# A change to a kernel

A Trainium2 kernel in raw Bass. Each change is traced through the code before it is run; then its result is given, and at the end why.

## The inputs

From the reference program:

~~~python
D_MODEL = 1024
BATCH = 1
SEQ = 256
DEPTH = 2
CHUNK = 64
N_EVEN = (DEPTH + 1) // 2
N_ODD = DEPTH // 2
EPS = 1e-6
NEG_INF = -1e30
HEAD_DIM = 64
A_HEADS = 8
A_KV_HEADS = 2
A_GROUP = A_HEADS // A_KV_HEADS
A_WINDOW = 128
A_WIN_CHUNKS = A_WINDOW // CHUNK
B_HEADS = 8
B_LEFT_CHUNKS = 8
B_MAX_REL = 256
A_Q_W = A_HEADS * HEAD_DIM
A_KV_W = A_KV_HEADS * HEAD_DIM
B_W = B_HEADS * HEAD_DIM
IN_W = A_Q_W + 2 * A_KV_W + 3 * B_W
IN_SPLITS = [A_Q_W, A_Q_W + A_KV_W, A_Q_W + 2 * A_KV_W, A_Q_W + 2 * A_KV_W + B_W, A_Q_W + 2 * A_KV_W + 2 * B_W]
MIX_W = A_Q_W + B_W
C_HEADS = 16
C_Q_LORA = 384
C_KV_LORA = 256
C_NOPE = 64
C_ROPE = 32
C_QK = C_NOPE + C_ROPE
C_V = 64
ROPE_THETA = 10000.0
Q_BLOCK = 128
D_FF = 2816
N_EXPERTS = 8
TOP_K = 2
EXPERT_FF = 3584
kernel_name = "hybrid_chunk_causal_swa_u2_mla_moe"
~~~

The reference program's inputs, by name, type and shape:

~~~text
x: float32 [1, 256, 1024]
ev_attn_norm: float32 [1, 1024]
ev_w_in: float32 [1, 1024, 2304]
ev_a_q_norm: float32 [1, 64]
ev_a_k_norm: float32 [1, 64]
ev_a_sinks: float32 [1, 8]
ev_b_q_norm: float32 [1, 64]
ev_b_k_norm: float32 [1, 64]
ev_b_rel_bias: float32 [1, 8, 513]
ev_w_out: float32 [1, 1024, 1024]
ev_ffn_norm: float32 [1, 1024]
ev_w_gate: float32 [1, 1024, 2816]
ev_w_up: float32 [1, 1024, 2816]
ev_w_down: float32 [1, 2816, 1024]
od_attn_norm: float32 [1, 1024]
od_w_dq: float32 [1, 1024, 384]
od_q_a_norm: float32 [1, 384]
od_w_uq: float32 [1, 384, 1536]
od_w_dkv: float32 [1, 1024, 288]
od_kv_a_norm: float32 [1, 256]
od_w_ukv: float32 [1, 256, 2048]
od_q_norm: float32 [1, 96]
od_k_norm: float32 [1, 96]
od_w_o: float32 [1, 1024, 1024]
od_ffn_norm: float32 [1, 1024]
od_router: float32 [1, 1024, 8]
od_e_gate: float32 [1, 8, 1024, 3584]
od_e_up: float32 [1, 8, 1024, 3584]
od_e_down: float32 [1, 8, 3584, 1024]
~~~

## The kernel

This version passes the check below. Parts that the changes do not touch are left out, as marked.

~~~python
from contextlib import ExitStack
import numpy as np
import concourse.bass as bass
from concourse import mybir
ALU = mybir.AluOpType
ACT = mybir.ActivationFunctionType
AX = mybir.AxisListType
F32 = mybir.dt.float32
F32R = mybir.dt.float32r
I32 = mybir.dt.int32
U32 = mybir.dt.uint32
P = 128
D = 1024
KD = D // P
SEQ = 256
TB = SEQ // P
# ... lines 17 to 21 left out
A_HEADS, A_KV, B_HEADS = 8, 2, 8
# ... lines 23 to 28 left out
N_EXP = 8
# ... lines 30 to 36 left out
NW = 512
RING = 7
PIECE = KD * NW
SPLITS = 4
QUARTER = PIECE // 4
LEAD = SPLITS
E_PLACES = 7 * (0, 1, 2, 3, 4) + (0, 1, 2, 3) + 9 * (0, 1, 2, 3, 4)
AHEAD = 4
HEADS0 = A_HEADS + B_HEADS
# ... lines 46 to 49 left out
E_PIECE = RING * PIECE // E_RING
# ... lines 51 to 73 left out
O_ORDER = ((0, 0), (0, 2), (0, 4), (1, 0), (0, 6), (1, 2), (1, 4), (1, 6))
O_AFTER = 2
O_TILES = {9: (0,), 12: (1,), 15: (2,), 16: (3,), 17: (4,), 18: (5,), 19: (6,), 20: (7,)}
# ... lines 77 to 79 left out
C_ID, C_TRI, C_IOTA, C_DIST, C_MASK, C_ROT = 0, 128, 256, 384, 768, 1152
C_TOK = C_ROT + TB * 2 * C_ROPE
C_ALL = C_TOK + TB
G_FWD = {0: 0, 1: KD, 2: 2 * KD, 3: 3 * KD}
# ... lines 84 to 86 left out
G_AK, G_BQ, G_BK, G_CQ, G_CK = (G_AQ + i for i in range(1, 6))
G_ALL = G_CK + 1
# ... lines 89 to 105 left out
    for b, at, keys in ((0, 0, P), (1, P, 2 * P)):
# ... lines 107 to 120 left out
def plan(w):
    pieces, quarters = [], []
    def add(stage, src, nk, n, place, kind="", c=0):
# ... lines 124 to 127 left out
        pieces.append(dict(stage=stage, src=src, nk=nk, n=n, place=place, kind=kind, c=c, per=per,
                           q0=first, q1=len(quarters)))
    def cols(ap, c0, n):
# ... lines 131 to 149 left out
    for j, (stage, src, nk, n) in enumerate(small):
# ... lines 151 to 154 left out
        at = [first + i for i, (c, _) in enumerate(O_ORDER) if c == j]
        pieces.append(dict(stage="o", src=cols(w["w_o"], j * NW, NW), nk=KD, n=NW, place=3 + j, kind="", c=j, per=2,
                           q0=at[0], q1=at[-1] + 1))
# ... lines 158 to 189 left out
def trunk(nc, a, out):
# ... lines 191 to 194 left out
    pieces, quarters = plan(weights)
# ... lines 196 to 203 left out
    with ExitStack() as ctx:
        def sb(name, shape, dt=F32):
            return ctx.enter_context(nc.sbuf_tensor(name, shape, dt))
        def sem(name):
            return ctx.enter_context(nc.semaphore(name))
        ring = sb("ring", [P, RING, PIECE])
        beside = sb("beside", [P, E_PIECE])
        w_hi = sb("w_hi", [P, SPLITS, QUARTER], F32R)
        w_lo = sb("w_lo", [P, SPLITS, QUARTER], F32R)
        flat = sb("flat", [P, 2 * TB * D])
        xres = flat[:, 0:TB * D].rearrange("p (t d) -> p t d", t=TB)
        h = sb("h", [P, TB, D])
        hT_hi = sb("hT_hi", [P, KD, SEQ], F32R)
        hT_lo = sb("hT_lo", [P, KD, SEQ], F32R)
        aT_hi = sb("aT_hi", [P, 5, SEQ], F32R)
        aT_lo = sb("aT_lo", [P, 5, SEQ], F32R)
# ... lines 220 to 224 left out
        g_cols = sb("g_cols", [P, G_ALL])
# ... lines 226 to 239 left out
        ident = cst[:, C_ID:C_ID + P]
        NORM = 66
# ... lines 242 to 249 left out
        acf = act_t[:, :, :].rearrange("p t n -> p (t n)")
# ... lines 251 to 277 left out
        bank = [ctx.enter_context(nc.psum_tensor(f"bank{i}", [P, NW], F32)) for i in range(8)]
# ... lines 279 to 284 left out
        lo_ready = sem("lo_ready")
        quarter_used = sem("quarter_used")
# ... lines 287 to 300 left out
        h_ready = sem("h_ready")
        first_hot = sem("first_hot")
        weighed = sem("weighed")
        hT_turned = sem("hT_turned")
        hT_hi_ready = sem("hT_hi_ready")
        hT_lo_ready = sem("hT_lo_ready")
        copied_act = sem("copied_act")
        copied_dve = sem("copied_dve")
        x_added = sem("x_added")
# ... lines 310 to 328 left out
        first_half = sem("first_half")
# ... lines 330 to 336 left out
        o_lo = sem("o_lo")
# ... lines 338 to 422 left out
        def o_bank(j, t):
            return bank[4 - 4 * j + t]
        first_o = pieces[stage_pieces("o")[0]]["q0"]
# ... lines 426 to 440 left out
        e_hi_at = [w_hi[:, p, :].rearrange("p (a n) -> p a n", a=8) for p in range(SPLITS)]
        e_hi_at += [hT_hi[:, :, CAP:2 * CAP]]
        e_lo_at = [w_lo[:, p, :].rearrange("p (a n) -> p a n", a=8) for p in range(SPLITS)]
        e_lo_at += [hT_lo[:, :, CAP:2 * CAP]]
        eT_hi = aT_hi[:, :, :].rearrange("p a n -> p (a n)")
        eT_lo = aT_lo[:, :, :].rearrange("p a n -> p (a n)")
# ... lines 447 to 456 left out
        spread = ones[:, :].rearrange("p (t j e) -> p t j e", t=TB, j=N_EXP)
        h_rows = nc.dram_tensor("h_rows", (SEQ, D), F32, kind="Internal").ap()
# ... lines 459 to 467 stand in the diff
        route_ready = sem("route_ready")
        gain_row_loaded = sem("gain_row_loaded")
# ... lines 470 to 478 left out
        e_once = sem("e_once")
# ... lines 480 to 502 left out
        X_ADDS = {0: 0, 1: 4, 2: 8, 3: 12}
# ... lines 504 to 524 left out
        def _(sp):
            def load_rows(which):
# ... lines 527 to 531 left out
                else:
                    sp.dma_start(sinks[:, :], a["ev_a_sinks"].to_broadcast([P, A_HEADS])).then_inc(rows_loaded, 16)
                    sp.dma_start(gq[:, :], a["od_q_norm"].to_broadcast([P, C_QK])).then_inc(rows_loaded, 16)
                    sp.dma_start(gk[:, :], a["od_k_norm"].to_broadcast([P, C_QK])).then_inc(rows_loaded, 16)
            sp.dma_start(cst[:, 0:C_TRI], const[:, 0:C_TRI]).then_inc(consts_loaded, 16)
            for half in range(2):
                cols = slice(half * NW, (half + 1) * NW)
# ... lines 539 to 543 left out
            for n, p in enumerate(pieces):
# ... lines 545 to 557 left out
                if before:
                    sp.wait_ge(lo_ready, pieces[before[-1]]["q1"])
                if p["stage"] == "ffn" and p["place"] >= 5 and all(pieces[m]["stage"] != "ffn" for m in before):
                    sp.wait_ge(pv_done, HEADS0)
# ... lines 562 to 573 left out
            for i in range(E_PIECES):
                if i < E_RING:
                    under = {i * E_PIECE // PIECE, ((i + 1) * E_PIECE - 1) // PIECE}
                    sp.wait_ge(lo_ready, max(p["q1"] for p in pieces if p["place"] in under))
                    if 5 in under or 6 in under:
                        sp.wait_ge(pv_done, HEADS)
                else:
                    sp.wait_ge(lo_ready, split_of_piece(i - E_RING))
                load(0, i, e_ring(i), e_arrived[i % E_RING])
                if i == E_RING - 1:
                    sp.wait_ge(x_added, X_ADDS[3])
                    sp.dma_start(out[0].rearrange("(t p) d -> p t d", p=P), xres[:, :, :]).then_inc(x_stored, 16)
            def load_narrow(s):
                e = sp.value_load(ids[0:1, bass.ds(upto(s, 2, 1), 1)], min_val=0, max_val=N_EXP - 1)
                for i in range(E_PIECES):
# ... lines 589 to 591 left out
                    if i < E_RING:
                        sp.wait_ge(lo_ready, upto(s, EQ, split_of_piece(E_PIECES - E_RING + i)))
                    elif is_beside(s, i - E_RING):
                        sp.wait_ge(lo_ready, split_of_piece(E_PIECES - E_RING))
# ... lines 596 to 598 left out
            def load_wide(s):
                e = sp.value_load(ids[0:1, bass.ds(upto(s, 2, 2), 1)], min_val=0, max_val=N_EXP - 1)
                for i in range(E_PIECES):
                    if i < E_RING:
                        sp.wait_ge(n_used, upto(s, E_PIECES, E_PIECES - E_RING + i + 1))
                    else:
                        sp.wait_ge(lo_ready, upto(s, EQ, EQ + split_of_piece(i - E_RING)))
# ... lines 606 to 615 left out
                load_wide((u, PLAIN))
            load_narrow((last, 0))
            sp.wait_ge(x_stored, 16)
# ... lines 619 to 653 stand in the diff
            tri = cst[:, C_TRI:C_TRI + P]
            pe.matmul(bank[5][:, 0:8], tri, mask(0), start=True, stop=True)
            pe.matmul(bank[5][:, 8:16], ones[:, :], mask(0), start=True, stop=False)
# ... lines 657 to 663 stand in the diff
                for k in range(KD):
                    for t in range(TB):
                        mm = pe.matmul(bank[1 + k // 4 * 2][:, (k % 4) * P:(k % 4 + 1) * P],
# ... lines 667 to 673 left out
            def turn_rows():
                for k in range(KD):
                    mm = pe.transpose(bank[1 + k // 4 * 2][:, (k % 4) * P:(k % 4 + 1) * P],
                                      he[:, k * P:(k + 1) * P], ident)
# ... lines 678 to 681 left out
            def quarter(s, n):
                pe.wait_ge(lo_ready, upto(s, EQ, NQ + n + 1))
# ... lines 684 to 692 left out
                mm.then_inc(quarter_used, 1)
# ... lines 694 to 801 left out
        def _(pe):
            normed = {stage_pieces(s)[0]: n for n, s in enumerate(("in", "ffn", "dq"))}
            def three(dst, hi, lo, whi, wlo, first, final):
                pe.matmul(dst, hi, whi, start=first, stop=False)
                pe.matmul(dst, lo, whi, start=False, stop=False)
                return pe.matmul(dst, hi, wlo, start=False, stop=final)
            def product(q, dst, s_hi, s_lo, ks=None):
                n, k0, kn = quarters[q]
                p = pieces[n]
                pe.wait_ge(lo_ready, q + 1)
                if n in normed:
                    pe.wait_ge(hT_lo_ready, KD * normed[n] + k0 + kn)
                for k in ks or range(k0, k0 + kn):
                    for o in range(0, p["n"], NW):
# ... lines 816 to 821 left out
                        if q in ROW_ENDS and o == 0 and k + 1 == k0 + kn:
                            mm.then_inc(first_half, 1)
                if ks is None or k0 + kn - 1 in ks:
                    mm.then_inc(quarter_used, 1)
                return mm
            def flags(p, k):
                if p["kind"] == "rows":
                    return k == 0 and p["c"] == 0, k == p["nk"] - 1 and p["c"] == 1
                if p["kind"] != "down":
                    return k == 0, k == p["nk"] - 1
                lastc = max(x["c"] for x in pieces if x["kind"] == "down")
                return k == 0 and p["c"] == 0, k == p["nk"] - 1 and p["c"] == lastc
# ... lines 834 to 837 left out
            def turn_norm(n, banks=range(4)):
                for b in banks:
                    if n == 0:
                        pe.wait_ge(x_loaded[b // 2], 16)
                    else:
                        pe.wait_ge(x_added, X_ADDS[n] - 2 * TB + TB * (b // 2 + 1))
                    for kk in range(2):
                        for t in range(TB):
                            k = 2 * b + kk
                            at = kk * SEQ + t * P
                            mm = pe.transpose(norm_bank(n, b)[:, at:at + P], xres[:, t, k * P:(k + 1) * P], ident)
                    mm.then_inc(hT_turned, 1)
            def turn_latents(ks, src, of):
                pe.wait_ge(copied_act, of["na"])
                pe.wait_ge(copied_dve, of["nd"])
                for k in ks:
                    for t in range(TB):
                        mm = pe.transpose(lat_at(k)[:, t * P:(t + 1) * P],
                                          src[:, t, (k - ks[0]) * P:(k - ks[0] + 1) * P], ident)
                mm.then_inc(lat_turned, 1)
            def o_tile(n):
                j, k0 = O_ORDER[n // 2]
                k = k0 + n % 2
                if k == 0:
                    pe.wait_ge(copied_act, lin[stage_lin("ukv")[-1][0]]["na"])
# ... lines 863 to 868 stand in the diff
                        prev = lin[i - 2]
                        pe.wait_ge(copied_act, prev["na"])
                        pe.wait_ge(copied_dve, prev["nd"])
                    p = pieces[c["piece"]]
                    for q in range(p["q0"], p["q1"]):
# ... lines 874 to 876 left out
                        if stage == "uq" and c["j"] == 0 and q == p["q1"] - 1:
                            turn_latents(range(3, 5), lkv, lin[i - 1])
            def keys_values(first, last):
                projection("ukv", lambda k, t: aT_hi[:, 3 + k, t * P:(t + 1) * P],
                           lambda k, t: aT_lo[:, 3 + k, t * P:(t + 1) * P], first, last)
            def in_quarter(q):
                i = quarters[q][0]
                if i >= 2 and quarters[q][1] == 0:
# ... lines 885 to 887 left out
            def out_quarter(q):
                n, k0, _ = quarters[q]
# ... lines 890 to 893 left out
                pe.wait_ge(o_lo, max(ORDER0.index(2 * k), ORDER0.index(2 * k + 1)) + 1)
# ... lines 895 to 897 left out
            def heads0():
# ... lines 899 to 910 left out
                for i in range(STEPS0):
# ... lines 912 to 928 left out
                    if 0 <= n < HEADS0 and n % 2:
                        pe.wait_ge(pT_ready, n + 1)
                        if n >= 3:
                            pe.wait_ge(o_lo, n - 1)
# ... lines 933 to 960 left out
            def attention(g0, g1):
                for i in range(g0, g1 + 5):
                    if i < g1:
                        qs, ks, _, w = sources(i)
                        if i >= HEADS0:
                            pe.wait_ge(k_ready, i - HEADS0 + 1)
# ... lines 967 to 995 left out
                    if g0 <= j < g1 and j % 2:
                        pe.wait_ge(pT_ready, j + 1)
                        if j >= 3:
                            pe.wait_ge(o_lo, j - 1)
# ... lines 1000 to 1041 left out
            def idle_matmuls(n):
                for _ in range(n):
                    pe.matmul(bank[6][:, 0:P], ones[:, :], ones[:, :], start=True, stop=True)
# ... lines 1045 to 1048 left out
            pe.transpose(bank[7][:, 0:G_ALL], g_rows, ident[0:G_ALL, 0:G_ALL]).then_inc(gains_turned, 1)
            idle_matmuls(3)
            turn_norm(0, (0, 1))
            idle_matmuls(6)
# ... lines 1053 to 1060 left out
            projection("dq", sT(hT_hi), sT(hT_lo))
            projection("dkv", sT(hT_hi), sT(hT_lo))
            pe.wait_ge(lat_lo, 3)
            projection("uq", sT(aT_hi), sT(aT_lo))
            pe.wait_ge(lat_lo, 5)
# ... lines 1066 to 1082 stand in the diff
                for t in range(TB):
# ... lines 1084 to 1095 stand in the diff
                act.wait_ge(quarter_used, NQ - (NQ - 1 - q) % SPLITS)
                act.activation(e_hi_at[q], eights(e_quarter(q)), ACT.Copy)\
# ... lines 1098 to 1111 stand in the diff
                                   bias=ss[:, 2 + t:3 + t], scale=1.0 / D)
            o.then_inc(norm_sqrt, 1)
            act.activation(rt[:, 0:1], eps[:, 0:1], ACT.Exp)
            for q in range(AHEAD - 2, AHEAD):
                first_split(q)
            act.wait_ge(h_ready, 2)
# ... lines 1118 to 1120 left out
            for t in range(TB):
                o = act.activation(route[:, 13, t:t + 1], route[:, 12, t:t + 1], ACT.Exp,
                                   scale=rinv[:, NORM + t:NORM + t + 1])
            o.then_inc(e_once, 1)
            def take_gathered(first):
                for m in range(2):
                    act.wait_ge(rows_turned, first + m)
                    act.activation(hT_hi[:, 4 * m:4 * m + 4, 0:CAP],
                                   bank[1 + 2 * m][:, :].rearrange("p (a n) -> p a n", a=4), ACT.Copy)\
# ... lines 1130 to 1132 left out
            def split(s, n):
# ... lines 1134 to 1137 left out
                act.wait_ge(quarter_used, upto(s, EQ, NQ + same_place_before(n) + 1))
                act.activation(e_hi_at[place_of(n)], eights(e_quarter(n)), ACT.Copy).then_inc(hi_ready, 1)
            def next_pair_taken(s, slot):
                act.wait_ge(y_ready, upto(s, 2, slot + 1))
                act.wait_ge(idx_ready, upto(s, 2, slot + 2))
                act.activation(cur_pair, next_pair, ACT.Copy).then_inc(gate_taken, 1)
            def wide(s):
# ... lines 1145 to 1149 left out
                for n in range(EQ):
                    if n + AHEAD < EQ:
                        split(s, n + AHEAD)
                    if n == 4 and opening(s):
                        act.wait_ge(idx_ready, 1)
                        act.activation(cur_pair, next_pair, ACT.Copy).then_inc(gate_taken, 1)
                    ended = ended_banks("gate", n)
                    if ended:
                        act.wait_ge(quarter_used, upto(s, EQ, NQ + n + 1))
# ... lines 1159 to 1170 left out
                act.wait_ge(quarter_used, upto(s, EQ, NQ + EQ))
                act.wait_ge(gate_taken, upto(s, 2, 1))
                act.wait_ge(idx_taken, upto(s, 2, 1))
                for half in range(2):
                    o = act.activation(ye[:, half * NW:(half + 1) * NW], bank[D_BANK[half]][:, :], ACT.Copy,
                                       scale=gate_cur)
                o.then_inc(y_ready, 1)
                next_pair_taken(s, 0)
            def narrow(s, after):
                act.wait_ge(gate_taken, upto(s, 2, 2))
                for b, (at, n) in enumerate(N_BLOCKS):
# ... lines 1182 to 1185 left out
                    act.activation(n_act[:, at:at + n], bank[b][:, 0:n], ACT.Silu, scale=rinv_cur).then_inc(n_silu, 1)
                for g, (first, tiles) in enumerate(N_TURNS):
                    act.wait_ge(n_turned, upto(s, 4, g + 1))
                    act.activation(n_actT[:, first * P:(first + tiles) * P], bank[N_T_BANK[g % 2]][:, 0:tiles * P],
                                   ACT.Copy).then_inc(n_actT_ready, 1)
# ... lines 1191 to 1197 left out
                act.activation(ye[:, 0:NW], bank[N_D_BANK][:, :], ACT.Copy, scale=gate_cur).then_inc(y_ready, 1)
# ... lines 1199 to 1214 left out
        def _(act):
# ... lines 1216 to 1221 left out
            def split_to(q1):
                while split[0] < min(q1, NQ):
                    q = split[0]
                    n, k0, kn = quarters[q]
# ... lines 1226 to 1234 left out
                    if q >= SPLITS:
                        act.wait_ge(quarter_used, q - SPLITS + 1)
# ... lines 1237 to 1241 left out
            def square_sums(n):
# ... lines 1243 to 1246 left out
                else:
                    act.wait_ge(x_added, X_ADDS[n])
# ... lines 1249 to 1251 left out
                act.activation(rt[:, NORM:NORM + TB], ss[:, NORM:NORM + TB], ACT.Sqrt, bias=eps[:, 0:1],
                               scale=1.0 / D).then_inc(norm_sqrt, 1)
            def norm(n):
# ... lines 1255 to 1259 left out
                for k in range(KD):
# ... lines 1261 to 1268 left out
                    act.activation(hT_hi[:, k, :], bank[k // 2][:, (k % 2) * SEQ:(k % 2 + 1) * SEQ], ACT.Copy,
                                   scale=g_cols[:, G_FWD[n] + k:G_FWD[n] + k + 1]).then_inc(hT_hi_ready, 1)
# ... lines 1271 to 1274 left out
            def projection(stage, then=None):
                for i, c in stage_lin(stage):
# ... lines 1277 to 1279 left out
                    if not c["add"]:
                        act.wait_ge(quarter_used, p["q1"])
                        scale = 1.0
                        if stage in FACTOR:
                            col, ready, n = FACTOR[stage]
                            act.wait_ge(ready, n)
                            scale = rinv[:, col:col + 1]
# ... lines 1287 to 1314 left out
            def heads0():
                act.wait_ge(rows_loaded, 48)
                for i in range(STEPS0):
                    for u in (0, 1) if i == 0 else ():
# ... lines 1319 to 1321 left out
                        if turns_k(u):
                            o = act.activation(kT_of(u), src[:, SEQ:2 * SEQ], ACT.Copy,
                                               scale=g_cols[:, G_AK:G_AK + 1])
# ... lines 1325 to 1342 left out
                    if i in TURN_STEP:
# ... lines 1344 to 1348 left out
                        else:
                            act.activation(qT0[:, u % 2, :], bank[0][:, 0:SEQ], ACT.Copy,
                                           scale=g_cols[:, G_BQ:G_BQ + 1])
                            act.activation(kT_of(u), bank[0][:, SEQ:2 * SEQ], ACT.Copy,
                                           scale=g_cols[:, G_BK:G_BK + 1]).then_inc(qkT_ready, 2)
# ... lines 1354 to 1412 left out
            def ffn():
                for n in stage_pieces("ffn"):
# ... lines 1415 to 1420 left out
                    if p["kind"] == "gate":
                        act.wait_ge(quarter_used, p["q1"])
                        act.wait_ge(rinv_ready, 2)
                        for t in range(TB):
                            s = act.activation(gs[:, t, 0:p["n"]], bank[gate_bank(c) + t][:, 0:p["n"]], ACT.Silu,
                                               scale=rinv[:, NORM + t:NORM + t + 1])
# ... lines 1427 to 1449 left out
            def lat_high(ks):
                act.wait_ge(lat_turned, 1 if ks[0] == 0 else 2)
# ... lines 1452 to 1464 left out
            act.activation(rt[:, 2:4], ss[:, 2:4], ACT.Sqrt, bias=eps[:, 0:1], scale=1.0 / Q_LORA).then_inc(lat_ss, 1)
# ... lines 1466 to 1485 left out
            for i, c in stage_lin("uq"):
# ... lines 1487 to 1493 left out
                act.wait_ge(quarter_used, p["q1"])
                act.wait_ge(lat_rinv, 1)
                act.activation(qc[:, 0, c["j"] * NW:(c["j"] + 1) * NW], bank[4 + 2 * (i % 2)][:, :], ACT.Copy,
                               scale=rinv[:, 2:3]).then_inc(copied_act, 1)
# ... lines 1498 to 1505 left out
            def key_value_out(j):
                i, c = stage_lin("ukv")[j]
                act.wait_ge(quarter_used, first_ukv + j + 1)
                for t in range(TB if j > 1 else 1):
                    act.activation(kv[:, t, j * NW:(j + 1) * NW], bank[4 + 2 * (i % 2) + t][:, :], ACT.Copy,
                                   scale=rinv[:, 64 + t:65 + t]).then_inc(copied_act, 1)
# ... lines 1512 to 1534 left out
            attention(HEADS0, HEADS)
            experts_act(act, link)
        def rope(eng, v, turned, table, link):
# ... lines 1538 to 1541 left out
            for at in (0, half):
                o = eng.tensor_tensor(turned[:, :, at:at + half], v[:, :, half - at:C_ROPE - at],
                                      table[:, C_ROPE + at:C_ROPE + at + half].unsqueeze(1).to_broadcast(heads),
                                      ALU.mult)
            link(o)
            link(eng.tensor_tensor(v, v, table[:, 0:C_ROPE].unsqueeze(1).to_broadcast([P, n, C_ROPE]),
                                   ALU.mult))
# ... lines 1549 to 1592 stand in the diff
                link(dve.tensor_reduce(m, src, AX.X, ALU.max))
                for t in range(TB):
# ... lines 1595 to 1600 left out
                    link(dve.scalar_tensor_tensor(R(3), R(2), -3e38, raw, ALU.mult, ALU.add))
            dve.tensor_tensor(route[:, 12, 0:TB], route[:, 11, 0:TB], route[:, 10, 0:TB], ALU.subtract)
            dve.tensor_tensor(R(0), R(2), R(4), ALU.add).then_inc(mask_ready, 1)
# ... lines 1604 to 1611 stand in the diff
            for t in range(TB):
                o = dve.scalar_tensor_tensor(R(3)[:, t, :], bank[5][:, 16:24], cst[:, C_TOK + t:C_TOK + t + 1],
                                             R(9)[:, t, :], ALU.add, ALU.mult)
# ... lines 1615 to 1620 stand in the diff
            dve.wait_ge(norm_sqrt, 4)
            dve.reciprocal(rinv[:, NORM:NORM + TB], rt[:, NORM:NORM + TB]).then_inc(rinv_ready, 1)
            dve.tensor_scalar(pick_t[:, :, 0:1], cst[:, C_TOK:C_TOK + TB].unsqueeze(2), -NOBODY, None, ALU.add)
            dve.tensor_scalar(lower, lower, 2.0 * NOBODY, None, ALU.add)
# ... lines 1625 to 1631 stand in the diff
                dve.tensor_scalar(idx_next, bank[7][:, 0:1], NOBODY, None, ALU.add)
                dve.tensor_copy(next_pair, bank[7][:, 1:3]).then_inc(idx_ready, 1)
            def take_halves_placed():
                dve.tensor_scalar(idx_next, bank[7][:, 0:1], 2.0, lower, ALU.mult, ALU.add)
                dve.tensor_copy(next_pair, bank[7][:, 1:3]).then_inc(idx_ready, 1)
            def take_gathered(first):
                for m in range(2):
                    dve.wait_ge(e_hi, first + m)
# ... lines 1640 to 1646 stand in the diff
            link(dve.scalar_tensor_tensor(key[:, 1:], cnt[:, 0, 1:], float(N_EXP), cst[:, C_IOTA + 1:C_IOTA + N_EXP],
                                          ALU.mult, ALU.subtract))
            by_e = [P, N_EXP, N_EXP]
            link(dve.tensor_tensor(higher, key.unsqueeze(1).to_broadcast(by_e), key.unsqueeze(2).to_broadcast(by_e),
# ... lines 1651 to 1658 left out
            def split(s, n):
                dve.wait_ge(hi_ready, upto(s, EQ, NQ + n + 1))
                dve.tensor_tensor(e_lo_at[place_of(n)], eights(e_quarter(n)), e_hi_at[place_of(n)].bitcast(F32),
                                  ALU.subtract).then_inc(lo_ready, 1)
            def next_cur(s, slot):
                at = bass.ds(upto(s, 2, slot + 1), 1)
                dve.tensor_copy(pick_t[:, :, 1:2], gate_t[:, :, at])
                dve.tensor_copy(cur[:, :].unsqueeze(2), pos_t[:, :, at]).then_inc(cur_ready, 1)
# ... lines 1667 to 1671 left out
            def wide(s):
# ... lines 1673 to 1678 left out
                for n in range(EQ):
# ... lines 1680 to 1682 left out
                    if ended:
                        dve.wait_ge(quarter_used, upto(s, EQ, NQ + n + 1))
# ... lines 1685 to 1741 left out
        def _(dve):
# ... lines 1743 to 1752 left out
            def split_to(q1):
                while split[0] < min(q1, NQ):
                    q = split[0]
                    n, k0, kn = quarters[q]
# ... lines 1757 to 1760 left out
                    dve.tensor_tensor(w_lo[:, q % SPLITS, 0:m], ring[:, p["place"], at:at + m],
                                      w_hi[:, q % SPLITS, 0:m].bitcast(F32), ALU.subtract).then_inc(lo_ready, 1)
                    split[0] += 1
            def norm(n):
# ... lines 1765 to 1771 left out
                for k in range(KD):
# ... lines 1773 to 1776 left out
                    dve.wait_ge(hT_hi_ready, KD * n + 2 * (k // 2) + 2)
                    dve.scalar_tensor_tensor(hT_lo[:, k, :], bank[k // 2][:, (k % 2) * SEQ:(k % 2 + 1) * SEQ],
                                             g_cols[:, G_FWD[n] + k:G_FWD[n] + k + 1], hT_hi[:, k, :].bitcast(F32),
                                             ALU.mult, ALU.subtract).then_inc(hT_lo_ready, 1)
# ... lines 1781 to 1785 left out
            def projection(stage, then=None):
                for i, c in stage_lin(stage):
# ... lines 1788 to 1794 stand in the diff
                            col = FACTOR[stage][0] + 1
                            o = dve.tensor_scalar(d, src, rinv[:, col:col + 1], None, ALU.mult)
                        else:
                            o = dve.tensor_copy(d, src)
                        o.then_inc(copied_dve, 1)
                        if then is not None:
# ... lines 1801 to 1806 stand in the diff
                            then(c["j"])
            def in_evict(i):
                dve.wait_ge(quarter_used, pieces[i]["q1"])
                dst, src = in_copy(i, 1)
                dve.tensor_scalar(dst, src, rinv[:, NORM + 1:NORM + 2], None, ALU.mult).then_inc(copied_dve, 1)
            def sums(i):
# ... lines 1813 to 1830 left out
                if i == 1:
# ... lines 1832 to 1835 left out
                    dve.tensor_tensor(v, v, r.to_broadcast([P, TB, A_KV, HD]), ALU.mult).then_inc(queries_ready, 1)
# ... lines 1837 to 1843 left out
            def heads0():
                dve.wait_ge(rows_loaded, 48)
                link(dve.tensor_scalar(sinks_neg[:, :], sinks[:, :], -1.0, None, ALU.mult))
                for i in range(STEPS0):
# ... lines 1848 to 1888 left out
                    if 0 <= n < HEADS0 and n % 2:
                        if n < A_HEADS:
                            for m in (n - 1, n):
                                g = ORDER0[m]
                                dve.wait_ge(o_hi, m + 1)
                                dve.tensor_tensor(o_place0(aT_lo, hT_lo, g), o_psum0(m),
                                                  o_place0(aT_hi, hT_hi, g).bitcast(F32), ALU.subtract)\
                                   .then_inc(o_lo, 1)
                        else:
                            dve.wait_ge(o_hi, n + 1)
                            dve.tensor_tensor(hT_lo[:, n // 2, :], bank[3][:, 0:SEQ],
                                              hT_hi[:, n // 2, :].bitcast(F32), ALU.subtract).then_inc(o_lo, 2)
# ... lines 1901 to 1909 left out
                for half in range(2):
                    if half == 0:
                        dve.wait_ge(first_half, 1)
                    else:
                        dve.wait_ge(quarter_used, pieces[stage_pieces("out")[-1]]["q1"])
                    for t in range(TB):
                        xs = xres[:, t, half * NW:(half + 1) * NW]
                        dve.tensor_tensor(xs, xs, bank[4 + 2 * t + half][:, :], ALU.add).then_inc(x_added, 1)
            def attention(g0, g1):
                dve.wait_ge(rows_loaded, 48)
                dve.wait_ge(tables_loaded, 16)
                for i in range(g0, g1 + 5):
# ... lines 1922 to 1955 left out
                    if g0 <= j < g1 and j % 2:
# ... lines 1957 to 1959 left out
                        dve.tensor_tensor(hT_lo[:, m, :], pair, hT_hi[:, m, :].bitcast(F32),
                                          ALU.subtract).then_inc(o_lo, 2)
# ... lines 1962 to 2019 left out
            def lat_low(ks):
                for k in ks:
                    dve.wait_ge(lat_hi, (2, 2, 3, 5, 5)[k])
                    col = G_QA + k
                    dve.scalar_tensor_tensor(aT_lo[:, k, :], lat_at(k), g_cols[:, col:col + 1],
                                             aT_hi[:, k, :].bitcast(F32), ALU.mult, ALU.subtract).then_inc(lat_lo, 1)
# ... lines 2026 to 2049 left out
            for i, c in stage_lin("uq"):
                p = pieces[c["piece"]]
                split_to(p["q1"] - 1 + LEAD - (c["j"] == 2))
                dve.wait_ge(quarter_used, p["q1"])
# ... lines 2054 to 2067 left out
            def key_value_out(j):
                i, c = stage_lin("ukv")[j]
                dve.wait_ge(quarter_used, first_ukv + j + 1)
# ... lines 2071 to 2107 left out
        def _(pool):
# ... lines 2109 to 2145 left out
            def make_k(c):
                if c >= KBUFS:
                    pool.wait_ge(qk_turned, HEADS0 + c - KBUFS + 1)
# ... lines 2149 to 2165 left out
                    pool.wait_ge(head_rinv, 3)
                make_k(c)
            pool.wait_ge(pv_done, HEADS)
# ... lines 2169 to 2174 stand in the diff
            link(pool.memset(zero_u, 0))
            R = lambda i: route[:, i, :].rearrange("p (t e) -> p t e", e=N_EXP)
            wide = lambda v: v.unsqueeze(2).to_broadcast([P, TB, N_EXP])
# ... lines 2178 to 2189 left out
            for b in range(2):
                at = [P, PAIRS, N_EXP]
                o = pool.tensor_tensor(chosen[:, :, b, :], rank.unsqueeze(1).to_broadcast(at),
# ... lines 2193 to 2278 left out
~~~

## The check

Each version is built for the chip and then run in the instruction-level simulator with its race detector on. The run must end, and the outputs must be finite and agree with the reference within bounds. A version can fail by a data race, a semaphore race, a deadlock, NaN or inf, wrong values, a read of memory that it has not written, or a refusal by the build. The simulator fills memory that was never written with NaN and refuses most reads of bytes that still belong to an earlier tile. The race detector takes semaphore waits and drains, with what follows from them, as order. Queue order serves between TensorE's matmuls and transposes, except in the row-tile case below; on another engine it does not order a compute instruction's write after an earlier compute instruction's read, whatever the distance. It also counts as data races, when nothing orders them, two engines on one PSUM bank and 32-partition quadrant, reads included; two matmuls from different row tiles of one tiling mode into one bank and quadrant; and two Pool instructions in which different Q7 cores both read or both write the same 16 partitions, the cores being counted from each operand's start partition. A wait on an engine's compute instruction covers its earlier compute instructions. Most reads of SBUF or PSUM bytes last written under another tensor's name are refused, padding included.

## Change 1, to the kernel above

~~~diff
--- before.py
+++ after.py
@@ -459,9 +459,11 @@
         h_halves = h_rows.rearrange("s (b d) -> (s b) d", b=2)
         out_halves = out[0].rearrange("s (b d) -> (s b) d", b=2)
         router = y[:, 0:KD * N_EXP]
-        logitsT = y[0:N_EXP, NW:NW + SEQ]
+        router_gained = y[:, KD * N_EXP:2 * KD * N_EXP]
+        xT_all = beside[:, 0:KD * SEQ].rearrange("p (k s) -> p k s", k=KD)
         logits_done = sem("logits_done")
-        logits_copied = sem("logits_copied")
+        router_ready = sem("router_ready")
+        o_block = sem("o_block")
         spare_ready = sem("spare_ready")
         mask_ready = sem("mask_ready")
         counted = sem("counted")
@@ -619,35 +621,40 @@
         def lat_at(k):
             b, half = (k // 2, k % 2) if k < 3 else (2, k - 3)
             return bank[b][:, half * SEQ:(half + 1) * SEQ]
-        def late_bank(k):
-            return bank[(2, 3, 0, 5)[k - KD // 2]]
+        def xT(ks, cols):
+            return xT_all[:, ks, cols]
+        def late_half(m):
+            return bank[(3, 0)[m]][:, 0:SEQ].rearrange("p (a n) -> p a n", a=2)
         def experts_pe(pe, three, turn_norm):
             def idle_matmuls(n):
                 for _ in range(n):
                     pe.matmul(bank[6][:, :], aT_hi[:, 1, 0:P], aT_hi[:, 1:3, :].rearrange("p a n -> p (a n)"),
                               start=True, stop=True)
-            def logits(k):
-                pe.wait_ge(hT_lo_ready, 3 * KD + k + 1)
-                es = slice(k * N_EXP, (k + 1) * N_EXP)
-                return three(bank[4][0:N_EXP, 0:SEQ], aT_hi[:, 0, es], aT_lo[:, 0, es], hT_hi[:, k, :], hT_lo[:, k, :],
-                             k == 0, k == KD - 1)
-            for k in range(KD // 2):
-                logits(k)
-            for t in range(TB):
+            def turn_late(t):
+                pe.wait_ge(hT_hi_ready, 3 * KD + 2)
                 pe.wait_ge(x_added, X_ADDS[3] - TB + t + 1)
                 for k in range(KD // 2, KD):
-                    mm = pe.transpose(late_bank(k)[:, t * P:(t + 1) * P], xres[:, t, k * P:(k + 1) * P], ident)
-                    if t == TB - 1:
-                        mm.then_inc(hT_turned, 1)
-            idle_matmuls(3)
-            for k in range(KD // 2, KD):
-                mm = logits(k)
-            mm.then_inc(logits_done, 1)
-            pe.wait_ge(logits_copied, 1)
-            for t in range(TB):
-                mm = pe.transpose(bank[4][:, SEQ + t * N_EXP:SEQ + (t + 1) * N_EXP],
-                                  logitsT[:, t * P:(t + 1) * P], ident[0:N_EXP, 0:N_EXP])
-            mm.then_inc(logits_done, 1)
+                    at = (k - KD // 2) % (4 if t == 0 else 2) * P
+                    b = 2 if t == 0 else (3, 0)[(k - KD // 2) // 2]
+                    mm = pe.transpose(bank[b][:, at:at + P], xres[:, t, k * P:(k + 1) * P], ident)
+                mm.then_inc(hT_turned, 1)
+            def logits(t, ks):
+                for k in ks:
+                    mm = pe.matmul(bank[4][:, SEQ + t * N_EXP:SEQ + (t + 1) * N_EXP],
+                                   xT_all[:, k, t * P:(t + 1) * P],
+                                   router_gained[:, k * N_EXP:(k + 1) * N_EXP], start=(k == 0), stop=(k == KD - 1))
+                return mm
+            first_half, last_half = range(KD // 2), range(KD // 2, KD)
+            turn_late(0)
+            pe.wait_ge(router_ready, 1)
+            logits(0, first_half)
+            turn_late(1)
+            pe.wait_ge(hT_hi_ready, 3 * KD + 3)
+            logits(0, last_half)
+            logits(1, first_half)
+            pe.wait_ge(hT_hi_ready, 3 * KD + 4)
+            pe.wait_ge(hT_lo_ready, 3 * KD + 1)
+            logits(1, last_half).then_inc(logits_done, 1)
             idle_matmuls(9)
             pe.wait_ge(mask_ready, 1)
             mask = lambda t: route[:, 0, t * N_EXP:(t + 1) * N_EXP]
@@ -657,7 +664,7 @@
             pe.matmul(bank[5][:, 8:16], tri, mask(1), start=False, stop=True)
             pe.matmul(bank[5][:, 16:24], ones[:, :], mask(0), start=True, stop=False)
             pe.matmul(bank[5][:, 16:24], ones[:, :], mask(1), start=False, stop=True).then_inc(counted, 1)
-            idle_matmuls(6)
+            idle_matmuls(4)
             def first_rows():
                 pe.wait_ge(h_ready, 2)
                 pe.wait_ge(first_hot, 1)
@@ -863,6 +870,20 @@
                     pe.wait_ge(copied_dve, lin[stage_lin("ukv")[-1][0]]["nd"])
                 pe.wait_ge(o_lo, HEADS0 + 2 * k + 2)
                 product(first_o + n // 2, lambda t, half: o_bank(j, t), sT(hT_hi), sT(hT_lo), (k,))
+            def o_last_quarter():
+                n = len(O_ORDER) - 1
+                j, k0 = O_ORDER[n]
+                q = first_o + n
+                p = pieces[quarters[q][0]]
+                pe.wait_ge(lo_ready, q + 1)
+                pe.wait_ge(o_lo, HEADS0 + 2 * k0 + 4)
+                for t in range(TB):
+                    for k in (k0, k0 + 1):
+                        at = (k - k0) * NW
+                        rows = slice(t * P, (t + 1) * P)
+                        mm = three(o_bank(j, t)[:, :], hT_hi[:, k, rows], hT_lo[:, k, rows],
+                                   w_hi[:, q % SPLITS, at:at + NW], w_lo[:, q % SPLITS, at:at + NW], *flags(p, k))
+                    mm.then_inc(quarter_used if t == TB - 1 else o_block, 1)
             def projection(stage, s_hi, s_lo, first=0, last=NW):
                 for i, c in stage_lin(stage)[first:last]:
                     if i >= 2:
@@ -1066,17 +1087,19 @@
             keys_values(0, 3)
             pe.wait_ge(queries_ready, 3)
             attention(HEADS0, HEADS)
-            for n in range(max(O_TILES[20]) + 1, 2 * len(O_ORDER)):
+            for n in range(max(O_TILES[20]) + 1, 2 * len(O_ORDER) - 2):
                 o_tile(n)
                 if n == 2 * O_ORDER.index((0, 6)) + 1 + O_AFTER:
                     turn_norm(3, (0, 1))
+            o_last_quarter()
             experts_pe(pe, three, turn_norm)
         def eights(ap):
             return ap.rearrange("p (a n) -> p a n", a=8)
         def experts_act(act, link):
-            act.wait_ge(gain_row_loaded, 32)
-            act.activation(aT_hi[:, 0, 0:KD * N_EXP], router, ACT.Copy)\
-               .then_inc(e_once, 1)
+            for m in range(2):
+                act.wait_ge(hT_turned, 4 * 3 + m + 1)
+                act.activation(xT(slice(2 * m, 2 * m + 2), slice(0, SEQ)),
+                               bank[2 + m][:, :].rearrange("p (a n) -> p a n", a=2), ACT.Copy).then_inc(hT_hi_ready, 1)
             act.activation(rt[:, 0:1], eps[:, 0:1], ACT.Sqrt)
             def half_squares(half, col):
                 act.wait_ge(x_added, X_ADDS[3] - TB + TB * half)
@@ -1084,12 +1107,6 @@
                     o = act.activation(gsf[:, t * NW:(t + 1) * NW], xres[:, t, half * NW:(half + 1) * NW], ACT.Square,
                                        accum_out=ss[:, col + t:col + t + 1])
                 return o
-            def high(k):
-                late = k >= KD // 2
-                act.wait_ge(hT_turned, 4 * 3 + (k - 1 if late else k // 2 + 1))
-                src = late_bank(k)[:, 0:SEQ] if late else bank[2 + k // 2][:, (k % 2) * SEQ:(k % 2 + 1) * SEQ]
-                act.activation(hT_hi[:, k, :], src, ACT.Copy,
-                               scale=g_cols[:, G_FWD[3] + k:G_FWD[3] + k + 1]).then_inc(hT_hi_ready, 1)
             def first_split(q):
                 if new_piece(q):
                     act.wait_ge(e_arrived[piece_at(q)], 16)
@@ -1098,14 +1115,14 @@
                    .then_inc(hi_ready, 1)
             link(half_squares(0, 0))
             act.activation(ss[:, 2:2 + TB], ss[:, 0:TB], ACT.Identity, bias=eps[:, 0:1], scale=1.0 / D)
-            for k in range(KD // 2):
-                if k % 2 == 0:
-                    act.wait_ge(quarter_used, first_o + O_ORDER.index((1, k)) + 1)
-                high(k)
-            for q in range(AHEAD - 2):
-                first_split(q)
-            for k in range(KD // 2, KD):
-                high(k)
+            first_split(0)
+            act.wait_ge(hT_turned, 4 * 3 + 3)
+            act.activation(xT(slice(KD // 2, KD), slice(0, P)), bank[2][:, :].rearrange("p (a n) -> p a n", a=4),
+                           ACT.Copy).then_inc(hT_hi_ready, 1)
+            act.wait_ge(hT_turned, 4 * 3 + 4)
+            act.activation(xT(slice(KD // 2, KD // 2 + 2), slice(P, SEQ)), late_half(0), ACT.Copy)\
+               .then_inc(hT_hi_ready, 1)
+            first_split(1)
             link(half_squares(1, NORM))
             for t in range(TB):
                 o = act.activation(rt[:, NORM + t:NORM + t + 1], ss[:, NORM + t:NORM + t + 1], ACT.Sqrt,
@@ -1549,44 +1566,34 @@
             return eng.tensor_tensor(v, v, turned, ALU.add)
         def experts_dve(dve, projection, split_to, link):
             R = lambda i: route[:, i, :].rearrange("p (t e) -> p t e", e=N_EXP)
-            def low(k):
-                late = k >= KD // 2
-                dve.wait_ge(hT_hi_ready, KD * 3 + (k + 1 if late else 2 * (k // 2) + 2))
-                src = late_bank(k)[:, 0:SEQ] if late else bank[2 + k // 2][:, (k % 2) * SEQ:(k % 2 + 1) * SEQ]
-                dve.scalar_tensor_tensor(hT_lo[:, k, :], src,
-                                         g_cols[:, G_FWD[3] + k:G_FWD[3] + k + 1], hT_hi[:, k, :].bitcast(F32),
-                                         ALU.mult, ALU.subtract).then_inc(hT_lo_ready, 1)
             def first_split(q):
                 dve.wait_ge(hi_ready, NQ + q + 1)
                 dve.tensor_tensor(e_lo_at[q], eights(e_quarter(q)),
                                   e_hi_at[q].bitcast(F32), ALU.subtract).then_inc(lo_ready, 1)
-            def gained(half):
-                at = slice(half * NW, (half + 1) * NW)
-                for t in range(TB):
-                    o = dve.tensor_tensor(h[:, t, at], xres[:, t, at], acf[:, at], ALU.mult)
-                o.then_inc(h_ready, 1)
             def between(j):
                 if j == 0:
                     split_to(NQ)
                     dve.wait_ge(gain_row_loaded, 32)
-                    dve.wait_ge(e_once, 1)
-                    dve.tensor_tensor(aT_lo[:, 0, 0:KD * N_EXP], router, aT_hi[:, 0, 0:KD * N_EXP].bitcast(F32),
-                                      ALU.subtract)
+                    by_k = lambda v: v.rearrange("p (k e) -> p k e", e=N_EXP)
+                    dve.tensor_tensor(by_k(router_gained), by_k(router),
+                                      g_cols[:, G_FWD[3]:G_FWD[3] + KD].unsqueeze(2).to_broadcast([P, KD, N_EXP]),
+                                      ALU.mult).then_inc(router_ready, 1)
                     dve.wait_ge(x_added, X_ADDS[3] - TB)
-                    gained(0)
+                    for t in range(TB):
+                        o = dve.tensor_tensor(h[:, t, 0:NW], xres[:, t, 0:NW], acf[:, 0:NW], ALU.mult)
+                    o.then_inc(h_ready, 1)
             projection("o", between)
-            for k in range(KD):
-                low(k)
+            dve.wait_ge(hT_turned, 4 * 3 + 4)
+            dve.tensor_copy(xT(slice(KD // 2 + 2, KD), slice(P, SEQ)), late_half(1)).then_inc(hT_lo_ready, 1)
             first_split(0)
-            dve.wait_ge(logits_done, 1)
-            dve.tensor_copy(logitsT, bank[4][0:N_EXP, 0:SEQ]).then_inc(logits_copied, 1)
+            first_split(1)
             dve.memset(key[:, 0:1], float(N_EXP * SEQ * TB))
             dve.tensor_reduce(lower, ident[:, CAP_N:], AX.X, ALU.add)
             below = cst[:, C_IOTA:C_IOTA + N_EXP].unsqueeze(1).to_broadcast([P, TB, N_EXP])
             link(dve.tensor_scalar(R(14), below, -float(N_EXP), None, ALU.add))
             wide = lambda v: v.unsqueeze(2).to_broadcast([P, TB, N_EXP])
             raw = bank[4][:, SEQ:SEQ + TB * N_EXP].rearrange("p (t e) -> p t e", e=N_EXP)
-            dve.wait_ge(logits_done, 2)
+            dve.wait_ge(logits_done, 1)
             for n, (src, hot, top) in enumerate(((raw, 2, 10), (R(3), 4, 11))):
                 m = route[:, top, 0:TB]
                 first = route[:, top, TB:2 * TB]
@@ -1604,8 +1611,6 @@
             dve.wait_ge(mask_ready, 1)
             dve.tensor_scalar(R(7), R(0), 2.0, -1.0, ALU.mult, ALU.add)
             link(dve.tensor_scalar(R(9), R(0), -1.0, 1.0, ALU.mult, ALU.add))
-            dve.wait_ge(x_added, X_ADDS[3])
-            gained(1)
             dve.wait_ge(counted, 1)
             earlier = bank[5][:, 0:TB * N_EXP].rearrange("p (t e) -> p t e", e=N_EXP)
             dve.tensor_tensor(R(5), earlier, R(7), ALU.mult)
@@ -1615,6 +1620,7 @@
             link(o)
             link(dve.tensor_tensor(R(8), R(3), R(5), ALU.add))
             iota = cst[:, C_IOTA:C_IOTA + CAP]
+            dve.wait_ge(h_ready, 2)
             for t in range(TB):
                 o = dve.tensor_scalar(oh[:, t, 0:CAP], iota, R(8)[:, t, 0:1], None, ALU.is_equal)
             o.then_inc(first_hot, 1)
@@ -1625,7 +1631,7 @@
             dve.wait_ge(rinv_ready, 4)
             dve.tensor_copy(pick_t[:, :, 2:3], rinv[:, NORM:NORM + TB].unsqueeze(2))
             link(dve.tensor_copy(cnt[:, 0, :], bank[5][:, 16:24]))
-            dve.wait_ge(e_once, 2)
+            dve.wait_ge(e_once, 1)
             link(dve.tensor_scalar(route[:, 15, 0:TB], route[:, 13, 0:TB], 1.0, None, ALU.add))
             dve.reciprocal(route[:, 15, 0:TB], route[:, 15, 0:TB]).then_inc(weighed, 1)
             def take_placed():
@@ -1640,7 +1646,6 @@
                     dve.tensor_tensor(hT_lo[:, 4 * m:4 * m + 4, 0:CAP],
                                       bank[1 + 2 * m][:, :].rearrange("p (a n) -> p a n", a=4),
                                       hT_hi[:, 4 * m:4 * m + 4, 0:CAP].bitcast(F32), ALU.subtract).then_inc(e_lo, 1)
-            first_split(1)
             first_split(2)
             take_gathered(1)
             first_split(AHEAD - 1)
@@ -1788,7 +1793,8 @@
                     p = pieces[c["piece"]]
                     for q in range(p["q0"], p["q1"]):
                         split_to(q + LEAD)
-                    dve.wait_ge(quarter_used, p["q1"])
+                    if not (c["add"] and c["j"] == 1):
+                        dve.wait_ge(quarter_used, p["q1"])
                     if not c["add"]:
                         d, src = dest[stage](1, c["j"], c["n"]), bank[5 + 2 * (i % 2)][:, 0:c["n"]]
                         if stage in FACTOR:
@@ -1801,6 +1807,8 @@
                             then(c["j"])
                     else:
                         for t in range(TB):
+                            if c["j"] == 1:
+                                dve.wait_ge(*((o_block, 1) if t == 0 else (quarter_used, p["q1"])))
                             xs = xres[:, t, c["j"] * NW:(c["j"] + 1) * NW]
                             dve.tensor_tensor(xs, xs, o_bank(c["j"], t)[:, :], ALU.add).then_inc(x_added, 1)
                         if then is not None:
@@ -2169,6 +2177,11 @@
             pool.dma_start(acf[:, 0:D], a["od_ffn_norm"].to_broadcast([P, D])).then_inc(gain_row_loaded, 16)
             pool.dma_start(router.rearrange("p (k e) -> p k e", e=N_EXP),
                            a["od_router"][0].rearrange("(k p) e -> p k e", p=P)).then_inc(gain_row_loaded, 16)
+            pool.wait_ge(gain_row_loaded, 32)
+            for t in range(TB):
+                pool.wait_ge(x_added, X_ADDS[3] - TB + t + 1)
+                o = pool.tensor_tensor(h[:, t, NW:], xres[:, t, NW:], acf[:, NW:D], ALU.mult)
+            o.then_inc(h_ready, 1)
             def gather(dst, src):
                 pool.indirect_dma_start(dst, None, src, bass.IndirectOffsetOnAxis(ap=idx_next, axis=0),
                                         bounds_check=src.shape[0] - 1, oob_is_err=False).then_inc(gathered, 16)
~~~

### Trace

1. Hunks in order.
 - Names: `router_gained` = y[:, 64:128]; `xT_all` = beside[:, 0:2048] as [P, 8, 256]. Semaphores `router_ready` and `o_block` come, `logits_copied` goes; the name `logitsT` goes too.
 - PE experts: `turn_late`, then `logits(t, ks)` straight into bank 4 columns 256..271; idle matmuls 6 to 4.
 - PE o: `o_last_quarter` replaces tiles 14 and 15, running t outermost.
 - ACT: copies into xT replace `high`; `first_split(0)` and `first_split(1)` move; one `e_once` increment goes.
 - DVE: `low` and `gained(1)` go; a router product and one xT copy come; `first_split(1)` moves up; waits on `logits_done` 1, `h_ready` 2 and `e_once` 1.
 - DVE projection: for j = 1 the wait is per t.
 - Pool: upper half of h.

2. o tiles. max(O_TILES[20])+1 = 8, so the loop runs n = 8..13, then the last quarter. `turn_norm(3, (0, 1))` fires at n = 2*4+1+2 = 11, still in range. The last entry is (1, 6): k = 6, 7, and the `o_lo` wait is HEADS0+2*6+4 = HEADS0+16, the same as the old k = 7 wait. q = first_o+7; `w_hi[:, q % SPLITS, at:at + NW]` with at = 0, 512 fills the 1024-wide quarter. `flags` gives start False for 6 and 7, stop on 7. Each bank (0 for t = 0, 1 for t = 1) accumulates both k on top of its open group, and no start intervenes in either bank. Increments: one `o_block`, one `quarter_used`. The old pair gave one `quarter_used`, since only the tile holding the last k incremented. Totals agree.

3. Does DVE read bank 0 too early? For j = 1, t = 0 it waits `(o_block, 1)`, set on the k = 7 matmul of bank 0. PE then writes bank 1 only, a different bank. t = 1 waits `quarter_used` q1 = first_o+8. x_added becomes 11, then 12. For j = 0 the plain wait stays. Sound.

4. turn_late counts. Three norms leave hT_turned 12 and hT_hi_ready 24. turn_norm(3) gives 13, 14 in banks 2 and 3 (the old code read `bank[2 + k // 2]`, k < 4). ACT waits 13 and 14, copies both, hT_hi_ready 26. PE turn_late(0) waits 26, then x_added 12-2+0+1 = 11, and writes bank 2 at 0, 128, 256, 384; hT_turned 15. turn_late(1) waits x_added 12 and writes k = 4, 5 to bank 3 and k = 6, 7 to bank 0; hT_turned 16. Bank 3's ACT reader is covered by 26, bank 0's DVE reader by x_added 11.

5. Copies out. ACT waits 15 and copies bank 2 as [P, 4, 128] into xT k 4..7, columns 0..127 (27); waits 16 and copies bank 3 as [P, 2, 128] into k 4, 5, columns 128..255 (28). DVE waits 16 and copies bank 0 into k 6, 7, columns 128..255; hT_lo_ready 25. ACT and DVE are on different banks while PE is in bank 4. The eight (k, t) blocks of the late half are each written once, and the layout of the early half, kk*256+t*128, matches `(a n)` with a = 2.

6. Does each logits read have its wait? (0, k 0..3): 26 waited. (0, k 4..7): 27. (1, k 0..3): 26. (1, k 4..7): 28 and hT_lo_ready 25. All met.

7. The PSUM page warns that a start clears has_written for the whole bank and quadrants. Bank 4: t = 0 starts at k = 0; turn_late(1) writes banks 3 and 0, not 4; t = 0 finishes before t = 1 starts. When t = 1 clears the bits, t = 0 needs only its data, which survives. Before that, bank 4 held o_bank(0, 0), whose DVE read precedes x_added 9. DVE reads `raw` after logits_done 1, on the last matmul; the idle matmuls that follow use bank 6. Closed.

8. Values. out = xT.T @ router_gained: [128 tokens, 8]. The gain of od_ffn_norm, formerly put on x through g_cols, now sits on the router by partition and k. The layout (k e) is that of the DMA. `raw` is [P, t, e] as before. Operands are both fp32, so no hi/lo pair is lacking. Legal for PE: SBUF operands, PSUM out, N = 8.

9. router_ready: DVE writes y[:, 64:128] after gain_row_loaded 32, disjoint from its y[:, 0:64] input. PE waits router_ready 1 before the first logits. The removed aT_hi[:, 0] and aT_lo[:, 0] copies have no remaining printed reader; the idle matmuls read aT_hi[:, 1:3].

10. Deadlock? ACT `first_split(0)` waits for quarter_used at most NQ, and now stands before the late copies. PE reaches NQ in o_last_quarter, before experts_pe; that needs lo_ready NQ, which DVE has issued at the latest by `split_to(NQ)` at j = 0, before its own o_block wait. Expert piece 0 is loaded by SP on lo_ready only. ACT `first_split(1)` comes after its bank 3 copy; DVE's first_split(1) waits it and depends on nothing later. PE logits(1, last) needs ACT's 28 and DVE's copy, both before those splits. No cycle.

11. Order of splits: DVE 0, 1, 2, 3 and ACT 0, 1, then 2, 3; each once. The moved write of w_lo[:, 1] follows hi_ready NQ+2, after ACT's quarter_used wait, so PE's old read is ordered.

12. h_ready now comes from DVE and Pool. Could the two unlike increments meet one wait? The printed waits (PE, ACT, DVE) all ask 2, the total. Moreover Pool waits x_added 11, which covers DVE's earlier h_ready. Pool reads xres[:, t, 512:] after x_added 11 and 12, and acf after gain_row_loaded 32. Both Pool instructions start at partition 0, so each core keeps its own partitions; inputs and output are SBUF. DVE waits h_ready 2 before oh, and Pool depends on neither. Later overwriters on ACT also wait 2.

13. e_once: now a single increment, from the Exp, and DVE waits 1. o_block and router_ready have one increment each. The local `first_half` range in experts_pe shadows the semaphore only there; `product` and DVE use the outer one.

14. beside: is it free? e_ring pieces of the first expert are placed over ring, as `i * E_PIECE // PIECE` shows. The is_beside load waits for expert splits, which DVE issues past logits_done. Any earlier use of it would stand in left-out lines, as E_RING does; 2048 floats fit if E_RING is at most 14. The old hT_hi write waits on quarter_used left with the writes they protected.

15. Weighing: no fault followed from the printed lines. The riskiest new access is the late xT half, written by two engines into beside and read by PE; `pe.wait_ge(hT_hi_ready, 3 * KD + 4)` and `pe.wait_ge(hT_lo_ready, 3 * KD + 1)` close it. What remains is unseen use of beside, y or h. The forecast is a pass.

Verdict before the run: it passes the check (chance of passing: 82 in 100).

### Result

The version passed the check.

## Why change 1 passed

A near version failed with a data race:

~~~text
PsumBankConflict: PSUM bank conflict (core 0): Activation READ(bank3) and the earlier DVE READ(bank3) both use PSUM bank 3, partitions 0-31, and nothing orders them: the earlier instruction is DVE instruction #552 and engine Activation is only synchronized with DVE instructions through #551.
Prior Instruction I-10531 : DVE TensorCopy wait:S[hT_turned]>=16 out=[dt.float32@beside_set+1664:[[3584, 128], [256, 2], [1, 128]]] in=[dt.float32@bank3_set+256:[[512, 128], [1, 256]]]  update:S[hT_lo_ready]++1
[cut]
~~~

From that version to this one:

~~~diff
--- before.py
+++ after.py
@@ -625,5 +625,5 @@
             return xT_all[:, ks, cols]
         def late_half(m):
-            return bank[3][:, m * SEQ:(m + 1) * SEQ].rearrange("p (a n) -> p a n", a=2)
+            return bank[(3, 0)[m]][:, 0:SEQ].rearrange("p (a n) -> p a n", a=2)
         def experts_pe(pe, three, turn_norm):
             def idle_matmuls(n):
@@ -635,6 +635,7 @@
                 pe.wait_ge(x_added, X_ADDS[3] - TB + t + 1)
                 for k in range(KD // 2, KD):
-                    at = (k - KD // 2) * P
-                    mm = pe.transpose(bank[2 + t][:, at:at + P], xres[:, t, k * P:(k + 1) * P], ident)
+                    at = (k - KD // 2) % (4 if t == 0 else 2) * P
+                    b = 2 if t == 0 else (3, 0)[(k - KD // 2) // 2]
+                    mm = pe.transpose(bank[b][:, at:at + P], xres[:, t, k * P:(k + 1) * P], ident)
                 mm.then_inc(hT_turned, 1)
             def logits(t, ks):
@@ -1620,4 +1621,5 @@
             link(dve.tensor_tensor(R(8), R(3), R(5), ALU.add))
             iota = cst[:, C_IOTA:C_IOTA + CAP]
+            dve.wait_ge(h_ready, 2)
             for t in range(TB):
                 o = dve.tensor_scalar(oh[:, t, 0:CAP], iota, R(8)[:, t, 0:1], None, ALU.is_equal)
~~~

The easiest place to break is the late transposes' evacuation, because ACT and DVE read it at the same time. Both wait for `hT_turned` 16 and nothing orders one after the other. In the passing version `late_half` picks `bank[(3, 0)[m]]`. ACT therefore reads k = 4, 5 of token block 1 from bank 3, and DVE reads k = 6, 7 from bank 0. `turn_late` places the transposes to match with `(3, 0)[(k - KD // 2) // 2]`.

In the near version both halves lay in bank 3, at columns 0..255 and 256..511. The message names the DVE copy from `bank3_set+256`, waiting `hT_turned` at 16, and an Activation read of bank 3. That read is likely the `late_half(0)` copy; its instruction is not printed. Disjoint columns do not help. The deciding rule is in the message and the stated check, and the PSUM page agrees: two engines on one bank and quadrant collide, reads included.

Bank 0 is free for the transposes because `turn_late(1)` waits for `x_added` 12, past DVE's read of `o_bank(1, 0)` at 11. PE reads `xT_all` for the last products only after `hT_hi_ready` 28 and `hT_lo_ready` 25. In bank 4, the start for t = 1 clears bits only after t = 0 has finished.

On a chip. No chip run of this version is shown, and a pass in the simulator leaves that open.

The trace in hindsight. The forecast was right. Step 5 decided it, noting that ACT's bank 3 copy and DVE's bank 0 copy are on different banks; steps 4 and 6 closed the writes and reads around them. Step 15 names the right copies, but by their destination in `beside`, and cites only the waits that order PE's reads; the near version failed at their source, for lack of the bank choice. Step 4 took the banks of `turn_norm(3)` from the removed `high`, as `norm_bank` is left out. Steps 10 and 14 rested partly on left-out load lines and on `E_RING`. The pass settles the doubts about `beside`, `y` and `h` for the simulator's check only.

To carry over. When a PSUM evacuation is split between ACT and DVE that wait for the same semaphore value, check that the halves lie in different banks (or quadrants), since disjoint columns of one bank still collide even when both only read. Then check that the transposes write each half where its reader looks.
